# Expert phase of the grouped MoE: on-chip buffer budget for split weights and block outputs, with more weight preparation ahead

A Trainium2 kernel in Tile, reviewed for correctness before it was run.

## The reference

~~~python
import jax, jax.numpy as jnp
from jax import lax
import numpy as np
D_MODEL = 1024
BATCH = 1
SEQ = 2048
DEPTH = 1
D_MIX = 2 * D_MODEL
D_MLSTM = D_MIX // 2
NH_MLSTM = 8
DH_MLSTM = D_MLSTM // NH_MLSTM
MLSTM_CHUNK = 128
D_LRU = D_MIX - D_MLSTM
NB_LRU = 8
BS_LRU = D_LRU // NB_LRU
LRU_C = 8.0
CONV_W = 4
N_EXPERTS = 32
N_GROUPS = 8
EXPERTS_PER_GROUP = N_EXPERTS // N_GROUPS
TOP_K = 2
D_FF = D_MODEL // 2
MOE_BLOCK = 128
DEEPNORM_ALPHA = (2 * DEPTH) ** 0.25
DEEPNORM_BETA = (8 * DEPTH) ** -0.25
LN_EPS = 1e-5
N_IN = 4 * D_MLSTM + 2 * NH_MLSTM + 2 * D_LRU
IN_SPLITS = (2 * D_MLSTM, 3 * D_MLSTM, 4 * D_MLSTM, 4 * D_MLSTM + NH_MLSTM,
             4 * D_MLSTM + 2 * NH_MLSTM, 4 * D_MLSTM + 2 * NH_MLSTM + D_LRU)
kernel_name = "hymba_mlstm_rglru_deepnorm_grouped_moe"
def layer_norm(x):
    xf = x.astype(jnp.float32)
    mu = jnp.mean(xf, axis=-1, keepdims=True)
    var = jnp.mean(jnp.square(xf - mu), axis=-1, keepdims=True)
    return ((xf - mu) * lax.rsqrt(var + LN_EPS)).astype(x.dtype)
def rms_norm(x):
    xf = x.astype(jnp.float32)
    return (xf * lax.rsqrt(jnp.mean(jnp.square(xf), axis=-1, keepdims=True) + LN_EPS)).astype(x.dtype)
def causal_depthwise_conv(x, w, b):
    s = x.shape[1]
    xp = jnp.pad(x, ((0, 0), (CONV_W - 1, 0), (0, 0)))
    y = b
    for k in range(CONV_W):
        y = y + xp[:, k:k + s] * w[k]
    return y
def mlstm_chunkwise(q, k, v, i_pre, log_f):
    bsz, nh, s, dh = q.shape
    nc = s // MLSTM_CHUNK
    def chunks(a):
        return jnp.moveaxis(a.reshape(bsz, nh, nc, MLSTM_CHUNK, *a.shape[3:]), 2, 0)
    causal = jnp.tril(jnp.ones((MLSTM_CHUNK, MLSTM_CHUNK), dtype=bool))
    def step(carry, xs):
        c_prev, n_prev, m_prev = carry
        qc, kc, vc, ic, lfc = xs
        b = jnp.cumsum(lfc, axis=-1)
        d_log = jnp.where(causal, b[..., :, None] - b[..., None, :] + ic[..., None, :], -jnp.inf)
        inter_log = b + m_prev[..., None]
        m_t = jnp.maximum(jnp.max(d_log, axis=-1), inter_log)
        scores = jnp.einsum('bhtd,bhsd->bhts', qc, kc) * jnp.exp(d_log - m_t[..., None])
        w_inter = jnp.exp(inter_log - m_t)
        num = (jnp.einsum('bhts,bhse->bhte', scores, vc)
               + w_inter[..., None] * jnp.einsum('bhtd,bhde->bhte', qc, c_prev))
        den = jnp.sum(scores, axis=-1) + w_inter * jnp.einsum('bhtd,bhd->bht', qc, n_prev)
        h = num / jnp.maximum(jnp.abs(den), jnp.exp(-m_t))[..., None]
        b_last = b[..., -1]
        g_log = b_last[..., None] - b + ic
        m_new = jnp.maximum(b_last + m_prev, jnp.max(g_log, axis=-1))
        decay = jnp.exp(b_last + m_prev - m_new)
        wk = jnp.exp(g_log - m_new[..., None])[..., None] * kc
        c_new = decay[..., None, None] * c_prev + jnp.einsum('bhsd,bhse->bhde', wk, vc)
        n_new = decay[..., None] * n_prev + jnp.sum(wk, axis=2)
        return (c_new, n_new, m_new), h
    init = (jnp.zeros((bsz, nh, dh, dh), jnp.float32),
            jnp.zeros((bsz, nh, dh), jnp.float32),
            jnp.zeros((bsz, nh), jnp.float32))
    _, hs = lax.scan(step, init, (chunks(q), chunks(k), chunks(v), chunks(i_pre), chunks(log_f)))
    return jnp.moveaxis(hs, 0, 2).reshape(bsz, nh, s, dh)
def linear_recurrence(a, x):
    def combine(left, right):
        a_l, x_l = left
        a_r, x_r = right
        return a_l * a_r, a_r * x_l + x_r
    _, h = lax.associative_scan(combine, (a, x), axis=1)
    return h
def hybrid_mixer(u, w_in, b_in, w_conv_m, b_conv_m, mh_norm_g, w_conv_r, b_conv_r,
                 w_a, b_a, w_x, b_x, lru_lambda, lru_norm_g, w_out):
    bsz, s, _ = u.shape
    f32 = jnp.float32
    proj = jnp.einsum('bsd,dn->bsn', u, w_in) + b_in
    qk, v, o_pre, i_pre, f_pre, x_r, g_r = jnp.split(proj, IN_SPLITS, axis=-1)
    qk = jax.nn.silu(causal_depthwise_conv(qk, w_conv_m, b_conv_m))
    q, k = jnp.split(qk, 2, axis=-1)
    def to_heads(a):
        return a.reshape(bsz, s, NH_MLSTM, DH_MLSTM).transpose(0, 2, 1, 3).astype(f32)
    h_m = mlstm_chunkwise(to_heads(q), to_heads(k) * DH_MLSTM ** -0.5, to_heads(v),
                          i_pre.astype(f32).transpose(0, 2, 1),
                          jax.nn.log_sigmoid(f_pre.astype(f32)).transpose(0, 2, 1))
    h_m = layer_norm(h_m.transpose(0, 2, 1, 3)).reshape(bsz, s, D_MLSTM)
    y_m = (jax.nn.sigmoid(o_pre.astype(f32)) * h_m).astype(u.dtype) * mh_norm_g
    xc = causal_depthwise_conv(x_r, w_conv_r, b_conv_r)
    xb = xc.reshape(bsz, s, NB_LRU, BS_LRU)
    r = jax.nn.sigmoid((jnp.einsum('bsnc,ncd->bsnd', xb, w_a).reshape(bsz, s, D_LRU) + b_a).astype(f32))
    ig = jax.nn.sigmoid((jnp.einsum('bsnc,ncd->bsnd', xb, w_x).reshape(bsz, s, D_LRU) + b_x).astype(f32))
    log_a = -LRU_C * r * jax.nn.softplus(-lru_lambda.astype(f32))
    x_in = jnp.sqrt(-jnp.expm1(2.0 * log_a)) * (ig * xc.astype(f32))
    h_r = linear_recurrence(jnp.exp(log_a), x_in)
    y_r = h_r.astype(u.dtype) * jax.nn.gelu(g_r)
    y_r = rms_norm(y_r.reshape(bsz, s, NB_LRU, BS_LRU)).reshape(bsz, s, D_LRU) * lru_norm_g
    y = jnp.concatenate([y_m, y_r], axis=-1)
    return jnp.einsum('bsm,md->bsd', y, w_out)
def grouped_moe(h, w_router, b_router, w_gate, w_up, w_down):
    t, d = h.shape
    f32 = jnp.float32
    affinity = jax.nn.sigmoid(h.astype(f32) @ w_router.astype(f32))
    sel = (affinity + b_router.astype(f32)).reshape(t, N_GROUPS, EXPERTS_PER_GROUP)
    group_score = jnp.sum(lax.top_k(sel, TOP_K)[0], axis=-1)
    grp = jnp.argmax(group_score, axis=-1).astype(jnp.int32)
    sel_in_grp = jnp.take_along_axis(sel, grp[:, None, None], axis=1)[:, 0]
    _, local = lax.top_k(sel_in_grp, TOP_K)
    experts = grp[:, None] * EXPERTS_PER_GROUP + local.astype(jnp.int32)
    gates = jnp.take_along_axis(affinity, experts, axis=1)
    gates = gates / jnp.sum(gates, axis=-1, keepdims=True)
    n_assign = t * TOP_K
    e_flat = experts.reshape(n_assign)
    tok_flat = jnp.repeat(jnp.arange(t, dtype=jnp.int32), TOP_K)
    order = jnp.argsort(e_flat)
    e_s, tok_s, g_s = e_flat[order], tok_flat[order], gates.reshape(n_assign)[order]
    counts = jnp.zeros((N_EXPERTS,), jnp.int32).at[e_flat].add(1)
    padded = (counts + MOE_BLOCK - 1) // MOE_BLOCK * MOE_BLOCK
    pend = jnp.cumsum(padded)
    pstart = pend - padded
    start = jnp.cumsum(counts) - counts
    dest = pstart[e_s] + jnp.arange(n_assign, dtype=jnp.int32) - start[e_s]
    n_blk = -(-n_assign // MOE_BLOCK) + N_EXPERTS
    rows = n_blk * MOE_BLOCK
    x_buf = jnp.zeros((rows, d), h.dtype).at[dest].set(h[tok_s])
    blk_start = jnp.arange(n_blk, dtype=jnp.int32) * MOE_BLOCK
    blk_e = jnp.minimum(jnp.searchsorted(pend, blk_start, side='right'), N_EXPERTS - 1)
    def expert_block(args):
        xb, e = args
        hid = jax.nn.silu(xb @ w_gate[e]) * (xb @ w_up[e])
        return hid @ w_down[e]
    y_buf = lax.map(expert_block, (x_buf.reshape(n_blk, MOE_BLOCK, d), blk_e))
    y = y_buf.reshape(rows, d)[dest] * g_s[:, None].astype(h.dtype)
    return jax.ops.segment_sum(y, tok_s, num_segments=t)
def setup_inputs(seed: int = 0) -> dict:
    key = jax.random.key(seed)
    ks = jax.random.split(key, 26)
    f32 = jnp.float32
    def nrm(k, shape, scale):
        return jax.random.normal(k, shape, f32) * scale
    x = nrm(ks[0], (BATCH, SEQ, D_MODEL), 1.0)
    c = nrm(ks[1], (BATCH, D_MODEL), 1.0)
    w_ada = nrm(ks[2], (DEPTH, D_MODEL, 6 * D_MODEL), 0.5 * D_MODEL ** -0.5)
    b_ada = nrm(ks[3], (DEPTH, 6 * D_MODEL), 0.02)
    w_in = nrm(ks[4], (DEPTH, D_MODEL, N_IN), D_MODEL ** -0.5)
    f_off = 4 * D_MLSTM + NH_MLSTM
    b_in = nrm(ks[5], (DEPTH, N_IN), 0.02).at[:, f_off:f_off + NH_MLSTM].add(
        jnp.linspace(3.0, 6.0, NH_MLSTM, dtype=f32))
    w_conv_m = nrm(ks[6], (DEPTH, CONV_W, 2 * D_MLSTM), CONV_W ** -0.5)
    b_conv_m = nrm(ks[7], (DEPTH, 2 * D_MLSTM), 0.02)
    mh_norm_g = 1.0 + nrm(ks[8], (DEPTH, D_MLSTM), 0.02)
    w_conv_r = nrm(ks[9], (DEPTH, CONV_W, D_LRU), CONV_W ** -0.5)
    b_conv_r = nrm(ks[10], (DEPTH, D_LRU), 0.02)
    w_a = nrm(ks[11], (DEPTH, NB_LRU, BS_LRU, BS_LRU), BS_LRU ** -0.5)
    b_a = nrm(ks[12], (DEPTH, D_LRU), 0.02)
    w_x = nrm(ks[13], (DEPTH, NB_LRU, BS_LRU, BS_LRU), BS_LRU ** -0.5)
    b_x = nrm(ks[14], (DEPTH, D_LRU), 0.02)
    a0 = jax.random.uniform(ks[15], (DEPTH, D_LRU), f32, 0.9, 0.999)
    lru_lambda = jnp.log(a0) - jnp.log1p(-a0)
    lru_norm_g = 1.0 + nrm(ks[16], (DEPTH, D_LRU), 0.02)
    w_out = nrm(ks[17], (DEPTH, D_MIX, D_MODEL), DEEPNORM_BETA * D_MIX ** -0.5)
    w_router = nrm(ks[18], (D_MODEL, N_EXPERTS), D_MODEL ** -0.5)
    b_router = nrm(ks[19], (N_EXPERTS,), 0.01)
    w_gate = nrm(ks[20], (DEPTH, N_EXPERTS, D_MODEL, D_FF), D_MODEL ** -0.5)
    w_up = nrm(ks[21], (DEPTH, N_EXPERTS, D_MODEL, D_FF), D_MODEL ** -0.5)
    w_down = nrm(ks[22], (DEPTH, N_EXPERTS, D_FF, D_MODEL), DEEPNORM_BETA * D_FF ** -0.5)
    ln_g = 1.0 + nrm(ks[23], (DEPTH, 2, D_MODEL), 0.02)
    ln_b = nrm(ks[24], (DEPTH, 2, D_MODEL), 0.02)
    return {"x": x, "c": c, "w_ada": w_ada, "b_ada": b_ada, "w_in": w_in, "b_in": b_in,
            "w_conv_m": w_conv_m, "b_conv_m": b_conv_m, "mh_norm_g": mh_norm_g,
            "w_conv_r": w_conv_r, "b_conv_r": b_conv_r, "w_a": w_a, "b_a": b_a, "w_x": w_x, "b_x": b_x,
            "lru_lambda": lru_lambda, "lru_norm_g": lru_norm_g, "w_out": w_out,
            "w_router": w_router, "b_router": b_router, "w_gate": w_gate, "w_up": w_up, "w_down": w_down,
            "ln_g": ln_g, "ln_b": ln_b}
def reference(x, c, w_ada, b_ada, w_in, b_in, w_conv_m, b_conv_m, mh_norm_g, w_conv_r, b_conv_r,
              w_a, b_a, w_x, b_x, lru_lambda, lru_norm_g, w_out, w_router, b_router,
              w_gate, w_up, w_down, ln_g, ln_b):
    bsz, s, d = x.shape
    cond = jax.nn.silu(c)
    for l in range(DEPTH):
        ada = cond @ w_ada[l] + b_ada[l]
        sh1, sc1, g1, sh2, sc2, g2 = [a[:, None, :] for a in jnp.split(ada, 6, axis=-1)]
        u = layer_norm(x) * (1.0 + sc1) + sh1
        y = hybrid_mixer(u, w_in[l], b_in[l], w_conv_m[l], b_conv_m[l], mh_norm_g[l],
                         w_conv_r[l], b_conv_r[l], w_a[l], b_a[l], w_x[l], b_x[l],
                         lru_lambda[l], lru_norm_g[l], w_out[l])
        x = layer_norm(DEEPNORM_ALPHA * x + g1 * y) * ln_g[l, 0] + ln_b[l, 0]
        u = layer_norm(x) * (1.0 + sc2) + sh2
        y = grouped_moe(u.reshape(bsz * s, d), w_router, b_router,
                        w_gate[l], w_up[l], w_down[l]).reshape(bsz, s, d)
        x = layer_norm(DEEPNORM_ALPHA * x + g2 * y) * ln_g[l, 1] + ln_b[l, 1]
    return x
_drawn_inputs = setup_inputs
def setup_inputs(seed=0):
    import zlib
    import numpy as np
    out = dict(_drawn_inputs(seed))
    spreads = {}
    factors = {'b_conv_m': 8.0,
     'mh_norm_g': 8.0,
     'b_conv_r': 5.768,
     'b_a': 8.0,
     'b_x': 8.0,
     'lru_norm_g': 8.0}
    for name, (base, spread) in spreads.items():
        noise = np.random.default_rng([zlib.crc32(name.encode()), seed]).standard_normal(out[name].shape)
        drawn = base * np.exp(spread * noise) if base else spread * noise
        out[name] = __import__('jax').numpy.asarray(drawn.astype(out[name].dtype))
    for name, factor in factors.items():
        out[name] = (out[name] * factor).astype(out[name].dtype)
    return out
~~~

## The kernel before

This version passed the check below.

Parts that the change does not touch are left out, as marked.

~~~python
import math
import concourse.bass as bass
import concourse.tile as tile
from concourse import mybir
from concourse.masks import make_identity
F32 = mybir.dt.float32
F32R = mybir.dt.float32r
I32 = mybir.dt.int32
AF = mybir.ActivationFunctionType
ALU = mybir.AluOpType
PSUM = bass.MemoryType.PSUM
DRAM = bass.MemoryType.DRAM
P = 128
D = 1024
S = 2048
KD = D // P
NT = S // P
CH = 512
NCHUNK = S // CH
JC = CH // P
NH = 8
EPS = 1e-5
ALPHA = 2.0 ** 0.25
NE = 32
DFF = 512
BIG = 1e30
LROW = S // P * NE
OFF = 64
GC0 = math.sqrt(2.0 / math.pi)
GC1 = GC0 * 0.044715
SQRT_DH = math.sqrt(128.0)
# ... lines 32 to 52 left out
def mixer_phase(tc, A, cn, ps, slots, y_dram, rows_dram, dec_dram, mods_dram, early):
# ... lines 54 to 63 left out
    with es:
        kp = es.enter_context(tc.tile_pool(name="kp", bufs=1, reuse_waits="tile"))
        sp = es.enter_context(tc.tile_pool(name="sp", bufs=4, reuse_waits="tile"))
        xp = es.enter_context(tc.tile_pool(name="xp", bufs=4, reuse_waits="tile"))
        tp = es.enter_context(tc.tile_pool(name="tp", bufs=1, reuse_waits="tile"))
        right = es.enter_context(contextlib.ExitStack())
        up = right.enter_context(tc.tile_pool(name="up", bufs=2, side="right", reuse_waits="tile"))
        wp = right.enter_context(tc.tile_pool(name="wp", bufs=5, side="right", reuse_waits="tile"))
        top = es.enter_context(contextlib.ExitStack())
        lp = top.enter_context(tc.tile_pool(name="lp", bufs=1, reuse_waits="tile"))
        rp = top.enter_context(tc.tile_pool(name="rp", bufs=2, reuse_waits="tile"))
# ... lines 75 to 78 left out
        def X(shape=(P, D)):
            return xp.tile(list(shape), F32, tag="x", name="x")
        def T(tag, bufs=1, shape=(P, CH), dt=F32):
            pool = lp if tag in ("wab", "xc", "g", "l1", "l2", "l3", "l4", "l5") else tp
            return pool.tile(list(shape), dt, tag=tag, name=tag, bufs=bufs)
        def pacc():
            return ps.tile([P, CH], F32, tag="acc", name="acc", bufs=3)
        def ptr():
            return ps.tile([P, CH], F32, tag="tr", name="tr", bufs=2)
# ... lines 88 to 110 left out
        def stats(x, keep=lambda op: op):
            st = sp.tile([P, 2, 6], F32, tag="st", name="st")
            for i in range(2):
                keep(nc.vector.bn_stats(st[:, i, :], x[i]))
            mv = sp.tile([P, 2], F32, tag="mv", name="mv")
            keep(nc.vector.bn_aggr(mv, st.rearrange("p a b -> p (a b)")))
            rs = sp.tile([P, 1], F32, tag="rs", name="rs")
# ... lines 118 to 120 left out
        def stats_s(x, step, s=None):
            if step == 0:
                st = sp.tile([P, 6], F32, tag="st", name="st0")
# ... lines 124 to 143 left out
        colA = kp.tile([P, P], F32, name="colA")
        colB = kp.tile([P, P], F32, name="colB")
# ... lines 146 to 150 left out
        cc = kp.tile([P, KD], F32, name="cc")
        ch_ = sp.tile([P, KD], F32, tag="s8", name="ch_")
# ... lines 153 to 155 left out
        cwm = kp.tile([P, 64], F32, name="cwm")
        cbm = kp.tile([P, 16], F32, name="cbm")
        hbo = kp.tile([P, 8], F32, name="hbo")
        hbg = kp.tile([P, 16], F32, name="hbg")
# ... lines 160 to 187 left out
        spz, sp2, sp4 = (kp.tile([P, 8], F32, name=n) for n in ("spz", "sp2", "sp4"))
        def softplus():
            lam = colA[:, 120:128]
            lp1 = sp.tile([P, 8], F32, tag="s8", name="lp1")
            lp2 = sp.tile([P, 8], F32, tag="s8", name="lp2")
# ... lines 193 to 197 left out
        cst = kp.tile([P, NH, 130], F32, name="cst")
        c4 = [None]
        hst = kp.tile([P, 8], F32, name="hst")
        halo = kp.tile([P, 24, 3], F32, name="halo")
# ... lines 202 to 204 left out
        for i in range(2):
            v_ = kp.tile([P, JC, 130], F32, name=f"vaug{i}")
            nc.gpsimd.memset(v_[:, :, 128:130], 1.0)
            vaug.append(v_)
        decb = kp.tile([P, 2, NH, JC], F32, name="decb")
        colsC = [kp.tile([P, JC, 24], F32, name=f"colsC{i}") for i in range(2)]
        gcar = kp.tile([NH, 1], F32, name="gcar")
        nc.gpsimd.memset(gcar, 0.0)
        bif = kp.tile([104, 1], F32, name="bif")
        nc.gpsimd.memset(bif, 0.0)
        stk = kp.tile([40, CH], F32, name="stk")
        nc.gpsimd.memset(stk, 0.0)
        ifw = kp.tile([P, KD, 104], F32R, name="ifw")
# ... lines 218 to 229 left out
        def emit_uT(c):
            uh = up.tile([P, KD, CH], F32R, tag="uh", name="uh")
            ul = up.tile([P, KD, CH], F32R, tag="ul", name="ul")
# ... lines 233 to 245 left out
        LRU, HEAD = (4112, 5136), (0, 1024, 2048, 3072)
# ... lines 247 to 251 left out
        def raw_w(i):
            raw = rp.tile([P, KD, P], F32, tag="raw", name="raw")
            return raw, nc.sync.dma_start(raw, w_in[:, seq[i]:seq[i] + P].rearrange("(k p) n -> p k n", p=P))
        def split_w(i, raw, keep=lambda op: op, eng=nc.vector):
            wh = wp.tile([P, KD, P], F32R, tag="wh", name="wh")
            wl = wp.tile([P, KD, P], F32R, tag="wl", name="wl")
            keep(nc.scalar.activation(wh, raw, AF.Copy))
            keep(eng.tensor_sub(wl, raw, wh.bitcast(F32)))
            wq[i] = (wh, wl)
            wstate["next"] += 1
            wstate["free"] -= 1
        def load_w():
            while wstate["free"] > 0 and wstate["next"] < len(seq):
                split_w(wstate["next"], raw_w(wstate["next"])[0])
        def passes(wh, wl, uh, ul):
            return ((wh, ul), (wh, uh), (wl, uh)) if wl else ((wh, ul), (wh, uh))
        def proj(wh, wl, c, m=P):
            p = done.pop((id(wh), c), None)
            if p is not None:
                return p
            p = pacc()
            ab = passes(wh, wl, *uT[c])
            for k in range(KD):
                for n, (a, b) in enumerate(ab):
# ... lines 276 to 286 left out
        def gates(c):
# ... lines 288 to 292 left out
            def g1():
# ... lines 294 to 296 left out
                i, f = (sp.tile([P, JC, NH], F32, tag=x_, name=x_, bufs=1) for x_ in ("gi", "gf"))
# ... lines 298 to 301 left out
                z, q, w = (sp.tile([P, JC, NH], F32, tag=x_, name=x_, bufs=1) for x_ in ("gz", "gq", "gw"))
# ... lines 303 to 305 left out
            def g2():
                pb = ptr()[:, 480:480 + JC * NH].rearrange("p (j n) -> p j n", n=NH)
                mm(pb, tri, r["lf"], start=True, stop=True)
                ab = sp.tile([P, JC, 40], F32, tag="ab", name="ab", bufs=1)
# ... lines 310 to 313 left out
            def g3():
# ... lines 315 to 321 left out
                mp = sp.tile([NH, JC], F32, tag="mp", name="mp")
# ... lines 323 to 335 left out
                dc = sp.tile([NH, JC], F32, tag="dc", name="dc")
# ... lines 337 to 367 left out
        def head(h, c, W):
# ... lines 369 to 422 left out
            def p1():
# ... lines 424 to 428 left out
                sc = ps.tile([P, CH], F32, tag="sc", name="sc", bufs=1)
# ... lines 430 to 433 left out
            def p2():
                for pr in range(JC // 2):
                    cu = ps.tile([P, 2, 130], F32, tag="pair", name="pair", bufs=2)
# ... lines 437 to 447 left out
            def p3():
                for pr in range(JC // 2):
                    nm_ = ps.tile([P, 2, 130], F32, tag="pair", name="pair", bufs=2)
# ... lines 451 to 457 left out
                    mv = sp.tile([P, 2, 2], F32, tag="mv2", name="mv2")
                    for jj in range(2):
                        st = sp.tile([P, 6], F32, tag="st1", name="st1")
                        nc.vector.bn_stats(st, nm_[:, jj, 0:P])
                        nc.vector.bn_aggr(mv[:, jj, :], st)
                    dd = sp.tile([P, 2], F32, tag="dd", name="dd")
# ... lines 464 to 485 left out
        def lru(b, c, W):
# ... lines 487 to 508 left out
            def q0():
                raw = rp.tile([P, KD, P], F32, tag="raw", name="raw")[:, 0:2, :]
                nc.sync.dma_start(raw[:, 0, :], A["w_a"][0, b])
                nc.sync.dma_start(raw[:, 1, :], A["w_x"][0, b])
                wh, wl = (T("wab", 2, (P, 2, P), F32R) for _ in range(2))
                nc.scalar.activation(wh, raw, AF.Copy)
                nc.gpsimd.tensor_sub(wl, raw, wh.bitcast(F32))
                xh, xl = T("l4", 1, dt=F32R), T("l5", 1, dt=F32R)
                nc.scalar.activation(xh, xc, AF.Copy)
                nc.vector.tensor_sub(xl, xc, xh.bitcast(F32))
                r["ab"] = (wh, xh), (wl, xh), (wh, xl)
            def q1():
                pr_, pi_ = pacc(), pacc()
# ... lines 522 to 542 left out
            def q2():
# ... lines 544 to 547 left out
                ss = sp.tile([P, JC], F32, tag="ss", name="ss")
# ... lines 549 to 598 left out
        sh1 = kp.tile([P, KD], F32, name="sh1")
        sc1 = kp.tile([P, KD], F32, name="sc1")
        def load_ada(g):
            wa = up.tile([P, KD, CH], F32, tag="uh" if g % 2 else "ul", name="wa")
# ... lines 603 to 615 left out
        def ada_cols(g, a):
# ... lines 617 to 619 left out
            pm = sp.tile([P, 4], F32, tag="pm", name="pm", bufs=2)
# ... lines 621 to 625 left out
        def parts(c, ks, todo):
            uh, ul = uT[c]
            for (wh, wl), m, p in todo:
                for k in ks:
                    ab = passes(wh, wl, uh, ul)
                    for n, (a, b) in enumerate(ab):
                        mm(p[:m], a[:, k, :], b[:, k, :], start=(k + n == 0), stop=(k == KD - 1 and n == len(ab) - 1))
        def bank(tag, n):
            return ps.tile([P, CH], F32, tag=tag, name="acc", bufs=n)
        def raw_pinned(i):
            raw, op = raw_w(i)
            pin(op)
            return raw
        x = zt[0]
        wa = [load_ada(0)]
# ... lines 641 to 678 left out
        for g in range(4):
# ... lines 680 to 712 left out
            if g == 2:
# ... lines 714 to 721 left out
                softplus()
        for (wh, _), _, p in first + second:
            done[id(wh), 0] = p
        wi_ = [0]
        def take(names, last):
            W = {}
# ... lines 728 to 736 left out
        def unit(f, idx, cs, names):
            last = [False]
            W = take(names, last)
# ... lines 740 to 743 left out
        for half in range(2):
            cs = (2 * half, 2 * half + 1)
            two = [unit(lru, n, cs, ("x", "g")) for n in range(2)]
            if half == 0:
# ... lines 748 to 757 left out
                for k in range(KD):
# ... lines 759 to 761 left out
                    while 2 * quarter < 3 * (k + 1):
                        quarter += 1
                        slots.within(quarter % 4) if quarter % 4 else slots.end()
                for (wh, _), _, p in third:
                    done[id(wh), 1] = p
                gates(1)
                next(two[0], None)
# ... lines 769 to 798 left out
def out_phase(tc, A, cn, ps, slots, y_dram, mods_dram, z_dram, u2_dram, lists, ring):
# ... lines 800 to 802 left out
    with ExitStack() as es:
        woh = [None] * 16
        wol = [None] * 16
        def pool(name, bufs=1, side=None):
            return es.enter_context(tc.tile_pool(name=name, bufs=bufs, side=side, reuse_waits="tile"))
        def place(parts, side=None, on=es):
            p = on.enter_context(tc.tile_pool(name=f"wo{parts[0][0]}", bufs=1, side=side, reuse_waits="tile"))
            new = []
            for m, hl in parts:
                hl = [p.tile([P, D], F32R, name=f"wo{n}{m}") if n in hl else None for n in "hl"]
# ... lines 813 to 822 left out
        def X(name):
            return xp.tile([P, D], F32, tag="x", name=name)
        def load_wo(m, X):
            raw = X("raw")
            nc.sync.dma_start(raw, A["w_out"][0, m * P:(m + 1) * P, :])
            return raw
        def split_wo(m, raw):
            nc.scalar.activation(woh[m], raw, AF.Copy, scale=gcol[:, m:m + 1])
            nc.vector.scalar_tensor_tensor(wol[m], raw, gcol[:, m:m + 1], woh[m].bitcast(F32),
                                           ALU.mult, ALU.subtract)
        ysp = {}
        def load_y(t, qs=(1, 0), yq=None):
            for q in qs:
                if yq:
                    raw = X0("yr").rearrange("p (k t) -> p k t", t=P)
                else:
                    raw = rp.tile([P, 8, P], F32, tag="yr", name="yr")
                yc = y_dram[t // JC][8 * q:8 * q + 8, :, t % JC * P:(t % JC + 1) * P]
                nc.sync.dma_start(raw, yc.rearrange("k p t -> p k t"))
                h = (yq or yp).tile([P, 8, P], F32R, tag="yh", name="yh")
                lo = (yq or yp).tile([P, 8, P], F32R, tag="yl", name="yl")
                nc.scalar.activation(h, raw, AF.Copy)
                nc.vector.tensor_sub(lo, raw, h.bitcast(F32))
                ysp[t, q] = (h, lo)
        fills = []
# ... lines 848 to 851 left out
        def banks():
            npo[0] += 1
            tags = (("acc", 3), ("acc", 3)) if npo[0] % 2 else (("acc", 3), ("sc", 1))
            return [ps.tile([P, CH], F32, tag=t, name="po", bufs=n) for t, n in tags]
# ... lines 856 to 877 left out
        with ExitStack() as first:
            yq = first.enter_context(tc.tile_pool(name="yq", bufs=1, reuse_waits="tile"))
# ... lines 880 to 909 left out
        place([(7, "hl")])
        tp = pool("tp2", 1)
        sp = pool("sp2", 2)
        place([(m, "hl") for m in (0, 3, 6, 1, 2, 5, 4)])
        for m in order[8:]:
            split_wo(m, raws[m] if m in raws else load_wo(m, X))
        start = tp.tile([P, 2, D], F32, tag="u2T", name="start")
# ... lines 917 to 920 left out
        for nm, src in (("g1", mods_dram[0:1]), ("lg", A["ln_g"][0, 0:1]), ("lb", A["ln_b"][0, 0:1]),
                        ("sc2", mods_dram[2:3]), ("sh2", mods_dram[1:2])):
            rowt[nm] = kp.tile([P, D], F32, name="row_" + nm)
# ... lines 924 to 929 left out
        wr = kp.tile([P, KD, 2 * NE], F32R, name="wr")
        brow = kp.tile([P, NE], F32, name="brow")
        raw = X("wr").rearrange("p (k n) -> p k n", k=KD)[:, :, 0:NE]
        nc.sync.dma_start(raw, A["w_router"].rearrange("(k p) n -> p k n", p=P))
        nc.scalar.activation(wr[:, :, 0:NE], raw, AF.Copy)
        nc.vector.tensor_sub(wr[:, :, NE:2 * NE], raw, wr[:, :, 0:NE].bitcast(F32))
        both = kp.tile([2 * NE, NE], F32, name="both")
        nc.vector.tensor_add(both, ident[0:2 * NE, 0:NE], ident[0:2 * NE, NE:2 * NE])
        nc.sync.dma_start(brow, A["b_router"].rearrange("(o n) -> o n", o=1).to_broadcast([P, NE]))
        it8 = kp.tile([P, 8], F32, name="it8")
        it32 = kp.tile([P, NE], F32, name="it32")
        nc.gpsimd.iota(it8, pattern=[[1, 8]], base=-OFF, channel_multiplier=0, allow_small_or_imprecise_dtypes=True)
        nc.gpsimd.iota(it32, pattern=[[1, NE]], base=-OFF, channel_multiplier=0, allow_small_or_imprecise_dtypes=True)
        macc = kp.tile([P, 2, NE], F32, name="macc")
        nc.gpsimd.memset(macc[:, 0, :], OFF / NE - 1.0 / P)
        src = kp.tile([P, NT, 2, 2], F32, name="src")
        nc.gpsimd.iota(src[:, :, :, 0], pattern=[[P, NT], [0, 2]], base=-S, channel_multiplier=1,
                       allow_small_or_imprecise_dtypes=True)
        def rstd(mv, eps):
            rs = sp.tile([P, 1], F32, tag="rs", name="rs")
# ... lines 950 to 952 left out
        def stats(x, eps):
            st = sp.tile([P, 2, 6], F32, tag="st", name="st")
            for i in range(2):
                nc.vector.bn_stats(st[:, i, :], x[:, i * 512:(i + 1) * 512])
            mv = sp.tile([P, 2], F32, tag="mv", name="mv")
# ... lines 958 to 991 left out
        def route1(t, u, r):
            if t % 2 == 0:
                r["h"] = tp.tile([P, KD, 2 * P], F32R, tag="u2T", name="u2h")
                r["l"] = ulp.tile([P, KD, 2 * P], F32R, tag="u2l", name="u2l")
            ts = slice(t % 2 * P, (t % 2 + 1) * P)
            for q in range(2):
                pt = ps.tile([P, CH], F32, tag="tr", name="tr", bufs=2)
# ... lines 999 to 1005 left out
        def flat():
            return ps.tile([P, 2, 130], F32, tag="pair", name="rt", bufs=2).rearrange("p a b -> p (a b)")
        def route2(r):
            pl = flat()[0:2 * NE, 0:2 * P]
            def part(k):
                mm(pl, wr[:, k, :], r["h"][:, k, :], start=(k == 0), stop=False)
                mm(pl, wr[:, k, :], r["l"][:, k, :], start=False, stop=(k == KD - 1))
                if k == KD - 1:
                    r["lt"] = ulp.tile([P, KD * 2 * P], F32, tag="u2l", name="lt")[0:2 * NE, 0:2 * P]
                    nc.scalar.activation(r["lt"], pl, AF.Copy)
            fills.extend(lambda k=k: part(k) for k in range(KD))
        def route3(t, r):
# ... lines 1018 to 1022 left out
            def S(tag, *shape):
                return sp.tile([P, *shape], F32, tag=tag, name=tag, bufs=1)
# ... lines 1025 to 1057 left out
            M = S("sel", 2, NE)
# ... lines 1059 to 1067 left out
        def route4(t, r):
# ... lines 1069 to 1071 left out
            q = sp.tile([P, 2, 2], F32, tag="q", name="q")
            tmp = sp.tile([P, 2, 2, NE], F32, tag="tmp", name="tmp", bufs=1)
# ... lines 1074 to 1077 left out
            qi = sp.tile([P, 2, 2], I32, tag="qi", name="qi")
            nc.vector.tensor_copy(qi, q)
            nc.vector.tensor_scalar(qi, qi, P - 1, None, ALU.bitwise_and)
            lo = sp.tile([P, 2, 2], F32, tag="qlo", name="qlo")
            nc.vector.tensor_copy(lo, qi)
            ri = sp.tile([P, 2, 2], I32, tag="ri", name="ri")
            nc.vector.scalar_tensor_tensor(q, q, NE / P, r["i"], ALU.mult, ALU.add)
            nc.vector.scalar_tensor_tensor(ri, lo, LROW - NE / P, q, ALU.mult, ALU.add)
            s = src[:, t - 1:t + 1, :, 0]
            nc.vector.tensor_sub(s, s, lo.rearrange("p j t -> p t j"))
            for i in range(2):
                for j in range(2):
                    nc.gpsimd.indirect_dma_start(
                        out=lists[j], out_offset=bass.IndirectOffsetOnAxis(ap=ri[:, j, i:i + 1], axis=0),
                        in_=src[:, t - 1 + i, j, :], in_offset=None)
        for ls in lists:
            nc.sync.dma_start(ls.rearrange("(p f) c -> p (f c)", p=P), zero)
        nc.sync.dma_start(z_dram[S:S + P, :], zero)
        for t in range(NT):
            if t + 1 < NT:
                load_y(t + 1)
            project(t)
        slots.drain()
        pc = flat()
        mm(pc[:, 0:NE], ones, macc[:, 0, :], start=True, stop=True)
        nc.vector.tensor_scalar(cn["cnt"], pc[:, 0:NE], 1.0 - OFF * P / NE, None, ALU.add)
def moe_phase(tc, A, cn, u2_dram, lists, z_dram, mods_dram, out, nstat=4):
    nc = tc.nc
    ident, cnt = cn["ident"], cn["cnt"]
    SPL, LATE = 15, 9
    RAW, AHEAD = 39 - 2 * SPL, SPL - 12
    NZ = 6
    order = [4 * (i % 8) + i // 8 for i in range(NE)]
    from contextlib import ExitStack
    with ExitStack() as es:
        tp = es.enter_context(tc.tile_pool(name="tp3", bufs=1, reuse_waits="tile"))
        sp = es.enter_context(tc.tile_pool(name="sp3", bufs=1, reuse_waits="tile"))
        wp = es.enter_context(tc.tile_pool(name="wp3", bufs=SPL, reuse_waits="tile"))
        ps = es.enter_context(tc.tile_pool(name="ps3", bufs=3, space=PSUM, reuse_waits="tile"))
        keep = tc.keep_in_program_order
        def mm(*a, **k):
            keep(nc.tensor.matmul(*a, **k))
        def tpose(o, i, idn=ident):
            keep(nc.tensor.transpose(o, i, idn))
        def copy(o, i, scale=1.0):
            keep(nc.scalar.activation(o, i, AF.Copy, scale=scale))
        def sub(o, a, b):
            keep(nc.vector.tensor_sub(o, a, b))
        raws = {}
        ws = {}
        nload = [0]
        def load(upto, queue=nc.sync):
            while nload[0] < min(upto, 12 * NE):
                e, i = divmod(nload[0], 12)
                e = order[e]
                t = wp.tile([P, D], F32, tag="raw", name="raw", bufs=RAW)
                if i < 8:
                    k = i % 4
                    src = A["w_up" if i >= 4 else "w_gate"][0, e, 256 * k:256 * (k + 1), :]
                    op = queue.dma_start(t.rearrange("p (k f) -> p k f", f=DFF), src.rearrange("(k p) f -> p k f", p=P))
                else:
                    op = queue.dma_start(t, A["w_down"][0, e, P * (i - 8):P * (i - 7), :])
                if queue is nc.gpsimd:
                    keep(op)
                raws[nload[0]] = t
                nload[0] += 1
        def high(e, *ks):
            if e < NE:
                for i in (12 * e + k for k in ks if 12 * e + k not in ws):
                    h = wp.tile([P, D], F32R, tag="wh", name="wh", bufs=SPL)
                    copy(h, raws[i])
                    ws[i] = [h]
        def low(e, *ks):
            if e < NE:
                for i in (12 * e + k for k in ks if len(ws[12 * e + k]) == 1):
                    lo = wp.tile([P, D], F32R, tag="wl", name="wl", bufs=SPL)
                    sub(lo, raws.pop(i), ws[i][0].bitcast(F32))
                    ws[i].append(lo)
                    load(i + 1 + RAW)
        g2row = tp.tile([P, D], F32, name="g2row")
        nc.scalar.dma_start(g2row, mods_dram[3:4].to_broadcast([P, D]))
        def rows_tile(v=""):
            return tp.tile([P, D], F32, tag="xg" + v, name="xg", bufs=2 if v else 1)
        NB = nstat * NE
        spare = sp.tile([P, 1], F32, name="spare")
        nc.gpsimd.iota(spare, pattern=[[0, 1]], base=S, channel_multiplier=1, allow_small_or_imprecise_dtypes=True)
        def entries(src, n, tag):
            ls = []
            for j in range(2):
                if j and not tag:
                    l = rows_tile("i")[:, 0:2 * n].rearrange("p (n c) -> p n c", c=2)
                else:
                    l = sp.tile([P, n, 2], F32, tag=f"l{j}" + tag, name=f"l{j}")
                nc.sync.dma_start(l, src(j))
                ls.append(l)
            nc.vector.tensor_add(ls[0], ls[0], ls[1])
            rows = sp.tile([P, 2, n], I32, tag="rows" + tag, name="rows")
            nc.vector.tensor_scalar(rows[:, 1, :], ls[0][:, :, 0], spare, None, ALU.add)
            keep(nc.vector.tensor_scalar(rows[:, 0, :], rows[:, 1, :], S - 1, None, ALU.bitwise_and))
            return rows, ls[0][:, :, 1]
        nblk = sp.tile([P, NE], I32, name="nblk", bufs=1)
# ... lines 1179 to 1192 left out
        def turn(f):
            at, xg, v = f
            xh = tp.tile([P, KD, P], F32R, tag="xh" + v, name="xh", bufs=1)
            xl = tp.tile([P, KD, P], F32R, tag="xl" + v, name="xl", bufs=1)
            pts = {}
            def step(q):
                pt = ps.tile([P, CH], F32, tag="tr", name="tr", bufs=3)
# ... lines 1200 to 1215 left out
        def block(e, f, nxt=None, first=False, ahead=lambda: None):
# ... lines 1217 to 1239 left out
            th = tp.tile([P, DFF], F32, tag="th", name="th")
            hh = tp.tile([P, DFF], F32R, tag="hh", name="hh")
            hl = tp.tile([P, DFF], F32R, tag="hl", name="hl")
            if first:
                high(e, *range(AHEAD, 9))
                low(e, *range(AHEAD, 8))
            tags = (("gu", 2), ("gu", 2), ("gui", 1)) if first else (("gui", 1), ("tr", 3), ("tr", 3))
            pg, *pu = (lambda: [ps.tile([P, CH], F32, tag=t, name="pgu", bufs=n) for t, n in tags])()
# ... lines 1248 to 1251 left out
            if first:
                high(e, 9, 10, 11)
                low(e, *range(8, LATE))
            for q, n in ((0, 0), (0, 1), (1, 0), (0, 2)):
                ffn(pu[q], 4, qs[q], n)
            hid(0)
            if first:
                low(e, LATE)
            pth = ps.tile([P, CH], F32, tag="tr", name="tr", bufs=3)
            ffn(pu[1], 4, qs[1], 1)
            hid_t(0)
            ffn(pu[1], 4, qs[1], 2)
            hid(1)
            if first:
                low(e, LATE + 1)
            if nxt:
                nxt, step, out = turn(nxt)
                step(0)
            pd = [ps.tile([P, CH], F32, tag="pd", name="pd", bufs=2) for _ in range(2)]
            down(0)
            ahead()
            hid_t(1)
            if nxt:
                step(1)
                out(0)
            if first:
                low(e, *range(LATE + 2, 12))
                high(e + 1, 0)
            if nxt:
                out(1)
            for k in range(1, 4):
                down(k)
            if first:
                low(e + 1, 0)
                for k in range(1, AHEAD):
                    high(e + 1, k)
                    low(e + 1, k)
            yo = tp.tile([P, D], F32, tag="yo" if first else "yoi", name="yo")
            for n in range(2):
                ns = slice(n * CH, (n + 1) * CH)
                if first and e + 1 < NE:
                    copy(yo[:, ns], pd[n], scale=gate)
                else:
                    keep(nc.vector.scalar_tensor_tensor(yo[:, ns], pd[n], gate, g2row[:, ns], ALU.mult, ALU.mult))
            return nxt, (yo, row, first and e + 1 < NE)
        def narrow(e, f):
            (gate, row), xg, v = f
            H = P // 2
            lo, hi = slice(0, H), slice(H, P)
            x2 = tp.tile([P, KD, P], F32R, tag="xh" + v, name="x2", bufs=1)
            part = tp.tile([P, D], F32, tag="xl" + v, name="part", bufs=1)[lo]
            gate2 = sp.tile([P, 1], F32, tag="gate2", name="gate2")
            copy(gate2[hi], gate[lo])
            def split(o, pt):
                copy(o[:, :, lo], pt)
                sub(o[:, :, hi], pt, o[:, :, lo].bitcast(F32))
            for k4 in (slice(0, 4), slice(4, 8)):
                pt = ps.tile([P, CH], F32, tag="tr", name="tr", bufs=3)[:, 0:4 * H]
                for k in range(4):
                    kk = k4.start + k
                    tpose(pt[:, k * H:(k + 1) * H], xg[lo, kk * P:(kk + 1) * P], ident[lo, lo])
                split(x2[:, k4, :], pt.rearrange("p (k t) -> p k t", t=H))
            def ffn(pp, i0, c, mid=None):
                for k in range(KD):
                    if mid and k == 4:
                        mid()
                    for b in range(2):
                        w = ws[12 * e + i0 + k // 2][b]
                        mm(pp[:, 0:c.stop - c.start], x2[:, k, :], w[:, (k % 2) * DFF + c.start:(k % 2) * DFF + c.stop],
                           start=(k + b == 0), stop=(k + b == KD))
            def fold(o, pp, w):
                copy(w, pp[hi])
                keep(nc.vector.tensor_add(o, pp[lo], w))
            th = tp.tile([P, DFF], F32, tag="th", name="th")[lo]
            h2 = tp.tile([P, 4, P], F32R, tag="hh", name="h2")
            cs = slice(0, DFF // 2), slice(DFF // 2, DFF)
            pd = [ps.tile([P, CH], F32, tag="pd", name="pd", bufs=2) for _ in range(2)]
            def hid_t(q):
                pt = ps.tile([P, CH], F32, tag="tr", name="tr", bufs=3)
                for k in range(2):
                    c = (2 * q + k) * P
                    tpose(pt[:, k * H:(k + 1) * H], th[:, c:c + P], ident[lo, lo])
                split(h2[:, 2 * q:2 * q + 2, :], pt[:, 0:P].rearrange("p (k t) -> p k t", t=H))
            def down(k):
                for b in range(2):
                    for n in range(2):
                        mm(pd[n], h2[:, k, :], ws[12 * e + 8 + k][b][:, n * CH:(n + 1) * CH],
                           start=(k + b == 0), stop=(k + b == 4))
            for q, c in enumerate(cs):
                pg = ps.tile([P, CH], F32, tag="gui", name="pg", bufs=1)
                pu = ps.tile([P, CH], F32, tag="tr", name="pu", bufs=3)
                ffn(pg, 0, c)
                fold(th[:, c], pg[:, 0:DFF // 2], part[:, c])
                keep(nc.scalar.activation(th[:, c], th[:, c], AF.Silu))
                ffn(pu, 4, c, (lambda: hid_t(0)) if q else None)
                fold(part[:, c], pu[:, 0:DFF // 2], part[:, DFF + c.start:DFF + c.stop])
                keep(nc.vector.tensor_mul(th[:, c], th[:, c], part[:, c]))
            down(0)
            hid_t(1)
            down(1)
            down(2)
            down(3)
            yo = tp.tile([P, D], F32, tag="yoi", name="yo")[lo]
            for n in range(2):
                ns = slice(n * CH, (n + 1) * CH)
                copy(part[:, ns], pd[n][hi], scale=gate2[hi])
                keep(nc.vector.scalar_tensor_tensor(yo[:, ns], pd[n][lo], gate[lo], part[:, ns], ALU.mult, ALU.add))
            return yo, row[lo], True
        def scaled(o):
            yo, row, scale = o
            if scale:
                keep(nc.gpsimd.tensor_mul(yo, yo, g2row[0:yo.shape[0]]))
            return yo, row
        def scatter(yo, row, to, **k):
            keep(nc.gpsimd.indirect_dma_start(out=to, out_offset=bass.IndirectOffsetOnAxis(ap=row, axis=0),
                                              in_=yo, in_offset=None, **k))
        def store(o):
            scatter(*scaled(o), z_dram, compute_op=ALU.add)
        def gather_z(row):
            return gather(row, rows_tile("i")[0:row.shape[0]], z_dram)
        def finish(o, z):
            x, row = scaled(o)
            n = x.shape[0]
            st = sp.tile([P, 16], F32, tag="st", name="st")[0:n]
            mv, rs = st[:, 12:14], st[:, 14:15]
            for i in range(2):
                ns = slice(i * CH, (i + 1) * CH)
                nc.vector.tensor_add(x[:, ns], x[:, ns], z[0:n, ns])
                nc.vector.bn_stats(st[:, 6 * i:6 * i + 6], x[:, ns])
            nc.vector.bn_aggr(mv, st[:, 0:12])
            nc.vector.tensor_scalar(rs, mv[:, 1:2], EPS, None, ALU.add)
            nc.gpsimd.tensor_tensor(rs, rs, cn["mhalf"][0:n, 0:1], ALU.pow)
            nc.vector.scalar_tensor_tensor(x, x, mv[:, 0:1], lg[0:n], ALU.subtract, ALU.mult)
            nc.vector.scalar_tensor_tensor(x, x, rs, lb[0:n], ALU.mult, ALU.add)
            return x, row
        def stats_z(x, keep=lambda op: op):
            st = sp.tile([P, 3], F32, tag="sz", name="sz", bufs=4)
# ... lines 1389 to 1401 left out
        def small(name, dt, *shape):
            return sp.tile([P, *shape, NE], dt, name=name, bufs=1)
# ... lines 1404 to 1421 left out
        def rest(i, n, fs):
# ... lines 1423 to 1431 left out
            with whole(1):
# ... lines 1433 to 1436 left out
                with whole(2):
                    tell(3)
                    store(block(i, turned(f))[1])
                    with whole(3):
                        nb = nc.values_load(nblk[0:1, e:e + 1], min_val=0, max_val=S // P)
                        with tc.For_i(3, nb, 1) as b:
                            store(block(i, turned(fetch_at(b * NE + e, fs[2])))[1])
        load(RAW)
        high(0, *range(RAW))
        cur = fetch(order[0], 0, rows_tile())
        low(0, *range(AHEAD))
        cur = turned(cur)
        nxt = fetch(order[1], 0, rows_tile())
        for i in range(NE - 1):
            e = order[i]
            n = nc.values_load(cnt[0:1, e:e + 1], min_val=0, max_val=S)
            cur, o = block(i, cur, nxt, first=True, ahead=lambda: tc.mark_branch_hint_location(f"more{i}", hint=n > P, engines=list(mybir.ALL_ENGINES)))
            xn = rows_tile() if i + 2 < NE else None
            def both():
                f = fetch(order[i + 2], 0, xn) if i + 2 < NE else None
                store(o)
                return f
            with tc.If(n > P, preferred_fallthrough_block=True, label=f"more{i}") as cmp:
                fs = rest_rows(i)
                nxt = both()
                rest(i, n, fs)
            with cmp.Else():
                both()
        i, e = NE - 1, order[NE - 1]
        junk = rows_tile()
        z = gather_z(cur[0][1])
        def room(tag, name):
            return wp.tile([P, D], F32, tag=tag, name=name, bufs=RAW if tag == "raw" else SPL)
        lg, lb = room("wh", "lg"), room("wl", "lb")
        xz = [room(t, "xz") for t in ("wh", "wl", "wh", "wl")]
        nc.scalar.dma_start(lg, A["ln_g"][0, 1:2].to_broadcast([P, D]))
        nc.scalar.dma_start(lb, A["ln_b"][0, 1:2].to_broadcast([P, D]))
        n = nc.values_load(cnt[0:1, e:e + 1], min_val=0, max_val=S)
        _, o = block(i, cur, first=True, ahead=lambda: tc.mark_branch_hint_location("last", hint=n > P, engines=list(mybir.ALL_ENGINES)))
        fin = finish(o, z)
        xz += [room("raw", "xz") for t in range(RAW)]
        xz += [room(t, "xz") for t in ("wh", "wl", "wh")]
        for t in range(NT):
            keep(nc.sync.dma_start(xz[t], z_dram[t * P:(t + 1) * P, :]))
        for t in range(NZ):
            norm_z(t, xz[t], stats_z(xz[t]))()
        cur = norm_z(NZ, xz[NZ], stats_z(xz[NZ], keep), keep)
        for t in range(NZ, NT):
            nxt = norm_z(t + 1, xz[t + 1], stats_z(xz[t + 1], keep), keep) if t + 1 < NT else None
            cur()
            cur = nxt
        scatter(*fin, out)
        def put(o):
            scatter(*finish(o, gather_z(o[1])), out)
        def more(i, n, b, f, xs):
            e = order[i]
            with tc.If(n > b * P + P // 2) as wide:
                t = turned(f)
                if b + 1 < nstat:
                    f2 = fetch(e, b + 1, xs, "i")
                put(block(i, t)[1])
                with tc.If(n > (b + 1) * P):
                    if b + 1 < nstat:
                        more(i, n, b + 1, f2, xs)
# ... lines 1501 to 1509 left out
def program(tc, A, out):
    from contextlib import ExitStack
    with ExitStack() as es:
        cp = es.enter_context(tc.tile_pool(name="cp", bufs=1, reuse_waits="tile"))
        dp = es.enter_context(tc.tile_pool(name="dp", bufs=1, space=DRAM))
        cn = consts(tc, cp)
        y_dram = [dp.tile([16, P, CH], F32, name=f"y_dram{c}") for c in range(NCHUNK)]
        rows_dram = dp.tile([2, NH, S], F32, name="rows_dram")
        dec_dram = dp.tile([NCHUNK, NH, JC], F32, name="dec_dram")
        mods_dram = dp.tile([4, D], F32, name="mods_dram")
        z_dram = dp.tile([S + P, D], F32, name="z_dram")
        u2_dram = dp.tile([S, D], F32, name="u2_dram")
        lists = [dp.tile([P * LROW, 2], F32, name=f"list{j}") for j in range(2)]
        with tc.tile_pool(name="ps", bufs=1, space=PSUM, reuse_waits="tile") as ps:
# ... lines 1524 to 1533 left out
def consts(tc, cp):
    nc = tc.nc
    cn = {}
    ident = cp.tile([P, P], F32, name="ident")
    make_identity(nc, ident)
    ones = cp.tile([P, P], F32, name="ones")
    nc.gpsimd.memset(ones, 1.0)
    mask = cp.tile([P, P], F32, name="mask")
# ... lines 1542 to 1544 left out
    tri = cp.tile([P, P], F32, name="tri")
# ... lines 1546 to 1548 left out
    mhalf = cp.tile([P, 8], F32, name="mhalf")
    nc.gpsimd.memset(mhalf, -0.5)
    tiny = cp.tile([P, 1], F32, name="tiny")
    nc.gpsimd.memset(tiny, 1e-34)
    cn["gcol"] = cp.tile([P, 16], F32, name="gcol")
    cn["cnt"] = cp.tile([P, NE], I32, name="cnt")
    cn.update(ident=ident, ones=ones, mask=mask, mhalf=mhalf, tiny=tiny)
    return cn
_INS = ["x", "c", "w_ada", "b_ada", "w_in", "b_in", "w_conv_m", "b_conv_m", "mh_norm_g", "w_conv_r", "b_conv_r",
        "w_a", "b_a", "w_x", "b_x", "lru_lambda", "lru_norm_g", "w_out", "w_router", "b_router",
        "w_gate", "w_up", "w_down", "ln_g", "ln_b"]
def kernel(**inputs):
# ... lines 1561 to 1565 left out
    for name in _INS:
        a = np.ascontiguousarray(inputs[name])
        arrays[f"in_{name}_dram"] = a
        A[name] = nc.dram_tensor(f"in_{name}_dram", a.shape, mybir.dt.from_np(a.dtype), kind="ExternalInput").ap()
    out = nc.dram_tensor("out_0_dram", (S + P, D), F32, kind="ExternalOutput").ap()
# ... lines 1571 to 1575 left out
~~~

## The change

The change gives the high halves of the split expert weights a ring of 16 tiles in place of 15, so that one more weight tile of the next expert is converted on the Scalar engine at the end of the current expert's first block. The space comes from the block output: the first block, the extra blocks and the half-width block now share one output tile tag. SBUF use stays the same, and the next expert's matmuls have a fourth high half ready when they start.

~~~diff
--- before.py
+++ after.py
@@ -1105,8 +1105,9 @@
     nc = tc.nc
     ident, cnt = cn["ident"], cn["cnt"]
     SPL, LATE = 15, 9
     RAW, AHEAD = 39 - 2 * SPL, SPL - 12
+    HIGH = SPL + 1
     NZ = 6
     order = [4 * (i % 8) + i // 8 for i in range(NE)]
     from contextlib import ExitStack
     with ExitStack() as es:
@@ -1143,9 +1144,9 @@
                 nload[0] += 1
         def high(e, *ks):
             if e < NE:
                 for i in (12 * e + k for k in ks if 12 * e + k not in ws):
-                    h = wp.tile([P, D], F32R, tag="wh", name="wh", bufs=SPL)
+                    h = wp.tile([P, D], F32R, tag="wh", name="wh", bufs=HIGH)
                     copy(h, raws[i])
                     ws[i] = [h]
         def low(e, *ks):
             if e < NE:
@@ -1285,9 +1286,10 @@
                 low(e + 1, 0)
                 for k in range(1, AHEAD):
                     high(e + 1, k)
                     low(e + 1, k)
-            yo = tp.tile([P, D], F32, tag="yo" if first else "yoi", name="yo")
+                high(e + 1, AHEAD)
+            yo = tp.tile([P, D], F32, tag="yo", name="yo")
             for n in range(2):
                 ns = slice(n * CH, (n + 1) * CH)
                 if first and e + 1 < NE:
                     copy(yo[:, ns], pd[n], scale=gate)
@@ -1350,9 +1352,9 @@
             hid_t(1)
             down(1)
             down(2)
             down(3)
-            yo = tp.tile([P, D], F32, tag="yoi", name="yo")[lo]
+            yo = tp.tile([P, D], F32, tag="yo", name="yo")[lo]
             for n in range(2):
                 ns = slice(n * CH, (n + 1) * CH)
                 copy(part[:, ns], pd[n][hi], scale=gate2[hi])
                 keep(nc.vector.scalar_tensor_tensor(yo[:, ns], pd[n][lo], gate[lo], part[:, ns], ALU.mult, ALU.add))
@@ -1465,9 +1467,9 @@
         i, e = NE - 1, order[NE - 1]
         junk = rows_tile()
         z = gather_z(cur[0][1])
         def room(tag, name):
-            return wp.tile([P, D], F32, tag=tag, name=name, bufs=RAW if tag == "raw" else SPL)
+            return wp.tile([P, D], F32, tag=tag, name=name, bufs={"raw": RAW, "wh": HIGH, "wl": SPL}[tag])
         lg, lb = room("wh", "lg"), room("wl", "lb")
         xz = [room(t, "xz") for t in ("wh", "wl", "wh", "wl")]
         nc.scalar.dma_start(lg, A["ln_g"][0, 1:2].to_broadcast([P, D]))
         nc.scalar.dma_start(lb, A["ln_b"][0, 1:2].to_broadcast([P, D]))
~~~

## The check

The check is the build for the chip, then a run in the instruction-level simulator with its race detector on. The run must end, and the outputs must be finite and agree with the reference within bounds. The ways it can end:

A. it passes
B. a data race: two accesses to the same memory (SBUF, PSUM or DRAM) that nothing orders, a PSUM bank conflict among them
C. a semaphore race: a wait that different increments can meet, or an increment or clear that is not ordered with a wait and can change what the wait sees
D. deadlock or hang: instructions wait on each other for ever, whether the build finds the cycle, the simulator stops, or the run times out
E. NaN or inf turns up in an output or on the way
F. wrong values: finite, but they differ from the reference by more than the check allows
G. a read of memory that was never written or still holds another tile's data, or an access out of bounds
H. the build refuses the kernel: no space, an operand or instruction that the hardware rules do not allow, or a check of the builder such as low-precision accumulation
I. the chip stops the program with an error

## The review, before the run

**SBUF budget.** A `[P, D]` F32 tile takes 4 KiB per partition. Tag `yoi` goes away (−4 KiB) and `wh` grows from 15 to 16 (+4 KiB). The net is zero, so space is no worry unless a part not shown still uses `yoi` or `wh` with the old count.

**`wh` ring.** The extra blocks traced in `rest(i, n, fs)` read all 12 high tiles of expert i, so those stay held through the `If`. Before the `If`, tiles k = 0, 1, 2 and now 3 of expert i+1 are also written. That is 12 + 4 = 16 = `HIGH`, an exact fit. Four slots carry into a block, eight are taken for k = 4..11, and four remain for the next expert.

**`wl` ring.** 12 + 3 = 15 = `SPL`, unchanged.

**Repeat conversion.** `high(e, *range(AHEAD, 9))` in the next block skips k = 3, because `ws` already holds it. `low` still finds a one-element list and does its subtraction there.

**`raw` ring.** `high(e + 1, AHEAD)` reads raw 12e+15. That load was issued by `load(i + 1 + RAW)` after low 12e+6. The raw tile is popped by the same later `low` as before, so nine slots still suffice.

**Last expert.** `room` now passes the matching count per tag. Twelve weights plus `lg` leave three `wh` slots for the four `xz` tiles, where there were two. Waiting on a slot there was already needed in the passing version.

**Numerics, PSUM, engine order.** The added Scalar copy is the same operation issued earlier. The PSUM tags and flags do not change. The output copy waits slightly longer on the Scalar engine, with no new cycle.

**The shared `yo` slot.** This place deserves the least trust. Pool `tp` has `bufs=1`, so tag `yo` has one slot. For i < 31 the accesses in traced order are:

1. `block(i, cur, nxt, first=True, ...)` writes yo#1 with `copy(yo[:, ns], pd[n], scale=gate)`.
2. Inside `tc.If(n > P, ...)`, `nxt = both()` runs `store(o)`, which multiplies yo#1 by `g2row` and scatters it.
3. Still inside the `If`, `rest(i, n, fs)` traces `store(block(...)[1])`, which first-writes yo#2 under the same tag.
4. Inside `cmp.Else()`, `both()` runs `store(o)` on yo#1 again.

A tile has one release, and it depends on all of its accessors. The release of yo#1 therefore depends on the multiply and scatter in the `Else`. yo#2 needs that one slot inside the `If`. The `If` is scheduled as a discrete unit, so the `Else` accesses cannot be scheduled until its body is finished. yo#2 waits for yo#1's release, and that release waits for code after yo#2.

At run time only one branch executes, so the `Else` accesses to yo#1 would never truly conflict with yo#2. The slot allocator sees live ranges, and the listing shows no release made per branch. The old tag choice `"yo" if first else "yoi"` gave the inner block its own slot and so avoided this.

Other code follows the same discipline. `xn = rows_tile()` is made before the `If`, and `more` passes one `xs` tile down its recursion. `turn` uses separate `xh`/`xhi` and `xl`/`xli` tags.

Users of the slot outside `rest` are safe. `finish` and `scatter(*fin, out)` for the last expert are traced before the nested branches. In `more`, each `put(block(...))` ends its own tile's accesses in one scope, and `narrow` should as well. Among the extra blocks, each store precedes the next output write.

A race or stale data is unlikely, since the tile dependencies would order any accepted reuse. The remaining doubt is whether the scheduler treats the two branches as exclusive when it frees a slot; if so, the kernel passes.

Chances: A 23%, B 2%, C 1%, D 66%, E 1%, F 1%, G 2%, H 4%, I 0%.

Forecast: D

## The result

The version deadlocked.

~~~text
DeadlockException: Deadlock detected!
Tile yo_16814 (needed by I-16670, BassTileConditionalBlock from kernel.py::1431) is waiting for a slot of tag 'yo' (without tag= or offset=, a tile's tag is its name) of pool 'tp3' (bufs=1); all of that tag's slots are held by yo_16636.
If the tiles on a line above must be live at the same time, raise bufs= for their tag or give some of them another tag.
  line 1573, in kernel: with tile.TileContext(nc) as tc:
~~~

## The repair

A later version passed the same check. Against the failing version:

~~~diff
--- before.py
+++ after.py
@@ -1099,20 +1099,20 @@
             project(t)
         slots.drain()
         pc = flat()
         mm(pc[:, 0:NE], ones, macc[:, 0, :], start=True, stop=True)
         nc.vector.tensor_scalar(cn["cnt"], pc[:, 0:NE], 1.0 - OFF * P / NE, None, ALU.add)
 def moe_phase(tc, A, cn, u2_dram, lists, z_dram, mods_dram, out, nstat=4):
     nc = tc.nc
     ident, cnt = cn["ident"], cn["cnt"]
     SPL, LATE = 15, 9
-    RAW, AHEAD = 39 - 2 * SPL, SPL - 12
     HIGH = SPL + 1
+    RAW, AHEAD = 39 - SPL - HIGH, SPL - 12
     NZ = 6
     order = [4 * (i % 8) + i // 8 for i in range(NE)]
     from contextlib import ExitStack
     with ExitStack() as es:
         tp = es.enter_context(tc.tile_pool(name="tp3", bufs=1, reuse_waits="tile"))
         sp = es.enter_context(tc.tile_pool(name="sp3", bufs=1, reuse_waits="tile"))
         wp = es.enter_context(tc.tile_pool(name="wp3", bufs=SPL, reuse_waits="tile"))
         ps = es.enter_context(tc.tile_pool(name="ps3", bufs=3, space=PSUM, reuse_waits="tile"))
         keep = tc.keep_in_program_order
@@ -1282,19 +1282,19 @@
                 out(1)
             for k in range(1, 4):
                 down(k)
             if first:
                 low(e + 1, 0)
                 for k in range(1, AHEAD):
                     high(e + 1, k)
                     low(e + 1, k)
                 high(e + 1, AHEAD)
-            yo = tp.tile([P, D], F32, tag="yo", name="yo")
+            yo = tp.tile([P, D], F32, tag="yo" if first else "yoi", name="yo")
             for n in range(2):
                 ns = slice(n * CH, (n + 1) * CH)
                 if first and e + 1 < NE:
                     copy(yo[:, ns], pd[n], scale=gate)
                 else:
                     keep(nc.vector.scalar_tensor_tensor(yo[:, ns], pd[n], gate, g2row[:, ns], ALU.mult, ALU.mult))
             return nxt, (yo, row, first and e + 1 < NE)
         def narrow(e, f):
             (gate, row), xg, v = f
@@ -1347,19 +1347,19 @@
                 keep(nc.scalar.activation(th[:, c], th[:, c], AF.Silu))
                 ffn(pu, 4, c, (lambda: hid_t(0)) if q else None)
                 fold(part[:, c], pu[:, 0:DFF // 2], part[:, DFF + c.start:DFF + c.stop])
                 keep(nc.vector.tensor_mul(th[:, c], th[:, c], part[:, c]))
             down(0)
             hid_t(1)
             down(1)
             down(2)
             down(3)
-            yo = tp.tile([P, D], F32, tag="yo", name="yo")[lo]
+            yo = tp.tile([P, D], F32, tag="yoi", name="yo")[lo]
             for n in range(2):
                 ns = slice(n * CH, (n + 1) * CH)
                 copy(part[:, ns], pd[n][hi], scale=gate2[hi])
                 keep(nc.vector.scalar_tensor_tensor(yo[:, ns], pd[n][lo], gate[lo], part[:, ns], ALU.mult, ALU.add))
             return yo, row[lo], True
         def scaled(o):
             yo, row, scale = o
             if scale:
                 keep(nc.gpsimd.tensor_mul(yo, yo, g2row[0:yo.shape[0]]))
@@ -1471,19 +1471,19 @@
             return wp.tile([P, D], F32, tag=tag, name=name, bufs={"raw": RAW, "wh": HIGH, "wl": SPL}[tag])
         lg, lb = room("wh", "lg"), room("wl", "lb")
         xz = [room(t, "xz") for t in ("wh", "wl", "wh", "wl")]
         nc.scalar.dma_start(lg, A["ln_g"][0, 1:2].to_broadcast([P, D]))
         nc.scalar.dma_start(lb, A["ln_b"][0, 1:2].to_broadcast([P, D]))
         n = nc.values_load(cnt[0:1, e:e + 1], min_val=0, max_val=S)
         _, o = block(i, cur, first=True, ahead=lambda: tc.mark_branch_hint_location("last", hint=n > P, engines=list(mybir.ALL_ENGINES)))
         fin = finish(o, z)
         xz += [room("raw", "xz") for t in range(RAW)]
-        xz += [room(t, "xz") for t in ("wh", "wl", "wh")]
+        xz += [room(t, "xz") for t in ("wh", "wl", "wh", "wh")]
         for t in range(NT):
             keep(nc.sync.dma_start(xz[t], z_dram[t * P:(t + 1) * P, :]))
         for t in range(NZ):
             norm_z(t, xz[t], stats_z(xz[t]))()
         cur = norm_z(NZ, xz[NZ], stats_z(xz[NZ], keep), keep)
         for t in range(NZ, NT):
             nxt = norm_z(t + 1, xz[t + 1], stats_z(xz[t + 1], keep), keep) if t + 1 < NT else None
             cur()
             cur = nxt
~~~

## Which parts matter

Each of these was run through the same check:

- only the part of the repair at lines 1108 to 1110 (from `RAW, AHEAD = 39 - 2 * SPL, SPL - 12`) of the failing version: was refused by the build ("IndexError: list index out of range /   line 1574, in kernel: program(tc, A, out) /   line 1535, in program: moe_phase(tc, A, cn, u2_dram, lists, z_dram, mods_dram, out)")
- only the part of the repair at lines 1291 to 1291 (from `yo = tp.tile([P, D], F32, tag="yo", name="yo")`) of the failing version: was refused by the build ("ValueError: Not enough space for pool "wp3" with 160 kb per partition, max_allocated=0 in MemoryType.SB. There was 156.125 kb per partition left /   Pool allocated at kernel.py:1116 /   line 1574, in kernel: program(tc, A, out)")
- only the part of the repair at lines 1356 to 1356 (from `yo = tp.tile([P, D], F32, tag="yo", name="yo")[lo]`) of the failing version: was refused by the build ("ValueError: Not enough space for pool "wp3" with 160 kb per partition, max_allocated=0 in MemoryType.SB. There was 156.125 kb per partition left /   Pool allocated at kernel.py:1116 /   line 1574, in kernel: program(tc, A, out)")
- the repair without its part at lines 1108 to 1110 (from `RAW, AHEAD = 39 - 2 * SPL, SPL - 12`) of the failing version: was refused by the build ("ValueError: Not enough space for pool "wp3" with 160 kb per partition, max_allocated=0 in MemoryType.SB. There was 156.125 kb per partition left /   Pool allocated at kernel.py:1116 /   line 1574, in kernel: program(tc, A, out)")
- the repair without its part at lines 1480 to 1480 (from `xz += [room(t, "xz") for t in ("wh", "wl", "wh")]`) of the failing version: was refused by the build ("IndexError: list index out of range /   line 1574, in kernel: program(tc, A, out) /   line 1535, in program: moe_phase(tc, A, cn, u2_dram, lists, z_dram, mods_dram, out)")
- only the part of the repair at lines 1480 to 1480 (from `xz += [room(t, "xz") for t in ("wh", "wl", "wh")]`) of the failing version: deadlocked, as before

## Why

**The fault.** Three lines meet. The pool is `tc.tile_pool(name="tp3", bufs=1, reuse_waits="tile")`, so the tag `yo`, whose tile calls pass no `bufs=`, has one slot. The change made `block` use `tag="yo"` for every output, and made `narrow` use `tag="yo"` as well. Before, only outputs with `first` took `yo`; nested blocks and `narrow` took `yoi`.

**Where the two tiles stand.** In `for i in range(NE - 1)` the order of the code is:

1. `cur, o = block(i, cur, nxt, first=True, ...)` writes the first output, which takes the only `yo` slot.
2. Inside `with tc.If(n > P, ...)`, `nxt = both()` runs `store(o)`, which reads it.
3. Still inside that `If`, `rest(i, n, fs)` traces further blocks, each with its own output tile.
4. Inside `cmp.Else()`, `both()` runs `store(o)` a second time.

The waiter is a `BassTileConditionalBlock` from `kernel.py::1431`. With the two lines that the change adds above it, this falls among the left-out lines of `rest`, so it belongs to step 3. The message names the holder only as `yo_16636`. In code order, the `yo` tile still live when `rest` runs is the one from step 1. An extra block shown in `rest` is stored in the scope that made it.

**Why nothing moves.** A tile's release depends on all its accessors. The first output is read again in the `Else`, which comes after the `If` body. The conditional block in `rest` therefore waits for the slot of the first output. On this reading, that slot is freed only after code which follows the conditional block. The build reports the wait and the tile that holds the slot.

**What the repair does.** Two lines restore the separate slot: `tag="yo" if first else "yoi"` in `block`, and `tag="yoi"` in `narrow`. Nested outputs no longer need the slot that the first output holds. That cures the overlap; it does not hide it from the check.

The other two lines pay for it. Three rings of 4 KiB tiles at 9 + 16 + 15 make 40 tiles, or 160 KiB. With `yoi` back, 156.125 kb is left. `RAW, AHEAD = 39 - SPL - HIGH, SPL - 12` makes `RAW` 8, so the rings are 39 tiles and 156 KiB. The `xz` list then has 4 + 8 + 3 = 15 entries for `NT` = 16, so a fourth entry is added to its last line.

**What the runs decide.**

- Either tag line alone, or the repair without the `RAW` line, was refused with "Not enough space". The tags need the smaller `RAW`.
- The `RAW` line alone, or the repair without the `xz` line, gave "list index out of range". The smaller `RAW` needs the longer `xz`.
- The `xz` line alone deadlocked as before, so by itself it does not cure the deadlock.

The sixteenth `wh` tile and `high(e + 1, AHEAD)` stay in the passing version, so they are not the fault.

**Not settled.** `RAW` with `xz` but without the tag lines was not run; by the code it leaves the single `yo` slot as it was. The repair without only one of its tag lines was not run either. `block` and `narrow` give their tiles the same name, and the body at line 1431 is left out, so the message does not say which of them asked for the slot. Whether the second `store(o)` in the `Else` is what holds the tile, or any tile made outside an `If` and read in it is held until the `If` ends, was not separated by a run.

## On a chip

Nothing reaches the chip, because the build stops while it assigns slots. At run time only one branch executes, and in the taken branch `store(o)` stands before the nested block's output, so the bytes could be shared if something ordered the two. This rests on the code and the tool message; no run shows it.

## The review in hindsight

The review named the cause and the letter. The deciding step was to list the accesses of the first output in code order, up to "Inside `cmp.Else()`, `both()` runs `store(o)` on yo#1 again", and to set one release over all accessors against a tag with one slot. It also saw that the old tag choice had kept the nested block apart.

Its budget arithmetic held: the rings fit at 40 tiles only because `yoi` was gone, which the space refusals confirm. Its count of 12 + 4 = 16 high tiles is consistent with the passing version, which keeps `HIGH` at 16.

It left open whether the scheduler treats the two branches as exclusive when it frees a slot. No line shown could close that. The run went against the change, though it did not separate this reason from a hold until the `If` ends. There is no real flaw to report.

## What to carry to other kernels

When two tags of a pool with `bufs=1` are merged to save space, list for each tile the first write and the last access in code order, counting accesses in both arms of an `If`. A tile first written before an `If` and still read in its `Else` keeps its slot through the whole `If` body, even if the taken branch is already done with it. If such a merge has to be undone, the space it saved has to come from elsewhere, as it came from the smaller `RAW` here. Lists sized by the shrunk ring must then be counted again.
